# A change to a kernel

A Trainium2 kernel in raw Bass. Each change is traced through the code before it is run; then its result is given, and at the end why.

## The inputs

From the reference program:

~~~python
D_MODEL = 1024
BATCH = 1
SEQ = 1024
DEPTH = 1
DEC_BATCH = 1
DEC_SEQ = 32
PAST_LEN = 128
CHUNK = 64
D_MIX = D_MODEL
HEAD_DIM = 64
ATTN_WIDTH = D_MIX // 2
N_HEADS = ATTN_WIDTH // HEAD_DIM
N_KV_HEADS = 2
GQA_REP = N_HEADS // N_KV_HEADS
WINDOW = 128
WIN_CHUNKS = WINDOW // CHUNK
WIN_KEEP = WINDOW
ATTN_SCALE = HEAD_DIM ** -0.5
NEG_BIG = -1e30
GMLP_WIDTH = D_MIX - ATTN_WIDTH
GMLP_CHUNK = 128
GMLP_GROUPS = 4
GMLP_GROUP_DIM = GMLP_WIDTH // GMLP_GROUPS
Q_COLS = N_HEADS * HEAD_DIM
KV_COLS = N_KV_HEADS * HEAD_DIM
IN_COLS = Q_COLS + 2 * KV_COLS + 2 * GMLP_WIDTH
SPLITS = (Q_COLS, Q_COLS + KV_COLS, Q_COLS + 2 * KV_COLS, Q_COLS + 2 * KV_COLS + GMLP_WIDTH)
D_FF = -(-8 * D_MODEL // (3 * 256)) * 256
kernel_name = "hybrid_swa_sink_gmlp_streaming_step"
_drawn_inputs = setup_inputs
def setup_inputs(seed: int = 0) -> dict:
    key = jax.random.key(seed)
    ks = jax.random.split(key, 20)
    f32 = jnp.float32
    nrm = lambda k, shape, s: (jax.random.normal(k, shape, f32) * s)
    return {
        "x_prompt": nrm(ks[0], (BATCH, SEQ, D_MODEL), 1.0),
        "x_sample": nrm(ks[1], (DEC_BATCH, DEC_SEQ, D_MODEL), 1.0),
        "cache_attn_k": nrm(ks[2], (DEPTH, DEC_BATCH, WIN_KEEP, N_KV_HEADS, HEAD_DIM), 1.0),
        "cache_attn_v": nrm(ks[3], (DEPTH, DEC_BATCH, WIN_KEEP, N_KV_HEADS, HEAD_DIM), 1.0),
        "g_mix": 1.0 + nrm(ks[4], (DEPTH, D_MODEL), 0.05),
        "w_in": nrm(ks[5], (DEPTH, D_MODEL, IN_COLS), D_MODEL ** -0.5),
        "attn_sinks": nrm(ks[6], (DEPTH, N_HEADS), 0.5),
        "gmlp_ln_g": 1.0 + nrm(ks[7], (DEPTH, GMLP_WIDTH), 0.05),
        "gmlp_ln_b": nrm(ks[8], (DEPTH, GMLP_WIDTH), 0.02),
        "gmlp_w_spatial": nrm(ks[9], (DEPTH, GMLP_GROUPS, GMLP_CHUNK, GMLP_CHUNK), GMLP_CHUNK ** -0.5),
        "gmlp_b_spatial": 1.0 + nrm(ks[10], (DEPTH, GMLP_GROUPS, GMLP_CHUNK), 0.1),
        "w_out": nrm(ks[11], (DEPTH, D_MIX, D_MODEL), D_MIX ** -0.5),
        "g_ffn": 1.0 + nrm(ks[12], (DEPTH, D_MODEL), 0.05),
        "w_gate": nrm(ks[13], (DEPTH, D_MODEL, D_FF), D_MODEL ** -0.5),
        "w_up": nrm(ks[14], (DEPTH, D_MODEL, D_FF), D_MODEL ** -0.5),
        "w_down": nrm(ks[15], (DEPTH, D_FF, D_MODEL), D_FF ** -0.5),
        "g_final": 1.0 + nrm(ks[16], (D_MODEL,), 0.05),
    }
def setup_inputs(seed=0):
    import zlib
    import numpy as np
    out = dict(_drawn_inputs(seed))
    spreads = {}
    factors = {'attn_sinks': 8.0, 'gmlp_ln_b': 2.955}
    for name, (base, spread) in spreads.items():
        noise = np.random.default_rng([zlib.crc32(name.encode()), seed]).standard_normal(out[name].shape)
        drawn = base * np.exp(spread * noise) if base else spread * noise
        out[name] = __import__('jax').numpy.asarray(drawn.astype(out[name].dtype))
    for name, factor in factors.items():
        out[name] = (out[name] * factor).astype(out[name].dtype)
    return out
~~~

## The kernel

This version passes the check below. Parts that the changes do not touch are left out, as marked.

~~~python
from contextlib import ExitStack
import concourse.bass as bass
from concourse import mybir
F32 = mybir.dt.float32
F32R = mybir.dt.float32r
ALU = mybir.AluOpType
ACT = mybir.ActivationFunctionType
AX_X = mybir.AxisListType.X
P = 128
D = 1024
SEQ, DEC = 1024, 32
TOK = SEQ + DEC
ROWS = SEQ // P + 1
SAMPLE = ROWS - 1
# ... lines 15 to 17 left out
KT = D // P
DH = 64
N_HEADS = 8
PAIRS = 4
# ... lines 22 to 29 left out
W_A11, W_S2, W_S1, W_S3, W_A12, W_S4, W_A22 = range(PRODUCTS)
X_T3, X_T4, X_T1, X_T2, X_B11, X_B21, X_B22 = range(PRODUCTS)
P1, P6, P5, P7, P2, P3, P4 = range(PRODUCTS)
X_OF = {P1: X_B11, P6: X_T2, P5: X_T1, P7: X_T3, P2: X_B21, P3: X_B22, P4: X_T4}
KH = KT // 2
HALF_W = [256, 272]
HALF_MAX = 272
BANK_1, BANK_6, BANK_A, BANK_B = [2, 4], [3, 5], [0, 6], [1, 7]
STAGES = 7
STAGE_PRODUCT = [P1, P2, P6, P5, P3, P7, P4]
F_B11, F_B21, F_T2, F_T1, F_B22, F_T3, F_T4 = range(STAGES)
PLAIN_OF = {F_B11: (0, 0), F_B21: (1, 0), F_B22: (1, 1)}
T_OF = {F_T1: 0, F_T2: 1, F_T3: 2, F_T4: 3}
A_A11, A_S2, A_S1, A_S4, A_S3, A_A12, A_A22 = range(STAGES)
A_OF = {P1: A_A11, P2: A_A12, P6: A_S2, P5: A_S1, P3: A_S4, P7: A_S3, P4: A_A22}
TILES = 4
GROUP = 2
GROUP_PAIRS = [2, 2, 2, 2, 2, 1]
GROUPS_A_FORM = len(GROUP_PAIRS)
RING = 8
STAGED_FORMS = 3
DOWN_A, DOWN_B = [3, 5, 2, 4], [0, 1, 6, 7]
SAMPLE_BANK = DOWN_B[3]
QUARTERS = [slice(DEC * x, DEC * x + DEC) for x in range(4)]
SAMPLE_TURNS = {(0, 2): 2, (0, 4): 2, (1, 0): 2, (1, 1): 2, (1, 2): 2, (1, 3): 1,
                (3, 0): 2, (3, 2): 2, (3, 4): 2, (4, 0): 2, (4, 2): 2, (4, 3): 1}
RAW_SLOTS = 2
def raws_before(n, g):
    return sum(c for at, c in SAMPLE_TURNS.items() if at < (n, g))
PIECES = 4
LAST_ORDER = [0, 2, 4, 6, 8, 1, 3, 5, 7]
PROJ = [("v", 0), ("g", 0), ("g", 1), ("g", 2), ("g", 3), ("u", 0), ("u", 1),
        ("k", 0), ("q", 0), ("q", 1), ("q", 2), ("q", 3), ("u", 2), ("u", 3)]
LATE_U = 12
PROJ_BLOCKS = [(0, 0), (1, 0), (0, 1), (1, 1), (0, 2), (1, 2)] + [
    (t, b) for t in range(2, len(PROJ)) for b in range(BLOCKS)]
N_PROJ = len(PROJ)
N_BLOCKS = len(PROJ_BLOCKS)
ATTN_BLOCK = PROJ_BLOCKS.index((PROJ.index(("q", 1)), 0))
def proj_bank(n):
    return n % 4 if n < ATTN_BLOCK else n % 2
# ... lines 71 to 84 stand in the diff
         ("block", 3, None), ("evac", 3), ("block", 4, None), ("evac", 4), ("split", 2),
         ("block", 5, None), ("evac", 5), ("split", 3)]
    turn = {("v", 0): 6, ("k", 0): 25}
    turn.update({("g", g): 3 * g + 7 for g in range(GROUPS)})
    w_out_after = {16: 0, 19: 1, 22: 2, 25: 3, 28: 4, 31: 5, 38: 6}
    q1 = PROJ.index(("q", 1))
    for n in range(6, N_BLOCKS):
        t, b = PROJ_BLOCKS[n]
        if q1 <= t < q1 + PAIRS:
            first = 5 * (t - q1) + 2 * b
            s += [("block", n, 0), ("tick", first), ("block", n, 1), ("evac", n)]
            if b < 2:
                s.append(("tick", first + 1))
        elif n == N_BLOCKS - 3:
            s += [("block", n, 0), ("tick", UNITS), ("block", n, 1), ("evac", n), ("tick", UNITS + 1)]
        elif n == N_BLOCKS - 2:
            s += [("block", n, 0), ("tick", UNITS + 2), ("block", n, 1), ("evac", n), ("cat", 0), ("cat", 1)]
        else:
            s.append(("block", n, None))
            if n == 6:
                s.append(("consts",))
            for what, at in turn.items():
                if at == n:
                    s.append(("turn",) + what)
            s.append(("evac", n))
        for g in range(GROUPS):
            if n == 3 * g + 8:
                s.append(("affine", g))
            if n == 3 * g + 11:
                s.append(("mix", g))
        if b == BLOCKS - 1 and t + 2 < N_PROJ:
            s.append(("split", t + 2))
        if b == BLOCKS - 1 and t == LATE_U:
            s.append(("late",))
        if n in w_out_after:
            s.append(("split", UNIT_WOUT + w_out_after[n]))
    s += [("cat", 2), ("split", UNIT_WOUT + 7)]
    for i in range(3, ROWS):
        s.append(("cat", i))
    return s
SCHEDULE = make_schedule()
STAGED = [item[1] for item in SCHEDULE if item[0] == "split"]
PLACE = {unit: n for n, unit in enumerate(STAGED)}
# ... lines 128 to 157 left out
def build(nc, a, o):
    x_rows = [a["x_prompt"][0, P * i:P * i + P, :] for i in range(SAMPLE)] + [a["x_sample"][0]]
    y_rows = [o["y_prompt"][0, P * i:P * i + P, :] for i in range(SAMPLE)] + [o["y_sample"][0]]
    with ExitStack() as ctx:
        def sb(name, shape, dt=F32):
            return ctx.enter_context(nc.sbuf_tensor(name, shape, dt))
        def sem(name):
            return ctx.enter_context(nc.semaphore(name))
        WORK = 15616
        work_at = -(-nc.sbuf_base // 32) * 32
        work = sb("work", [P, WORK])
        trans_at = -(-nc.sbuf_base // 32) * 32
        trans = sb("trans", [P, 2, TOK])
        h_at = -(-nc.sbuf_base // 32) * 32
        h_late = sb("h_late", [P, 2, KT, BLK_W[2]], F32R)
        h_first = sb("h_first", [P, 2, KT, BLK_W[0]], F32R)
        h_mid = sb("h_mid", [P, 2, KT, BLK_W[1]], F32R)
        h_blocks = [h_first, h_mid, h_late]
        wbuf_at = -(-nc.sbuf_base // 32) * 32
        wbuf = sb("wbuf", [P, KT * 2 * D], F32R)
        stage_at = -(-nc.sbuf_base // 32) * 32
        stage = sb("stage", [P, STAGE, D])
        gain = sb("gain", [P, D])
        wsp_at = -(-nc.sbuf_base // 32) * 32
        wsp_t = sb("wsp_t", [P, GROUPS, P])
        bsp = sb("bsp", [P, GROUPS, P])
        ident = sb("ident", [P, P])
        neg_half = sb("neg_half", [P, 9])
        neg_row = sb("neg_row", [1, DH])
        one_row = sb("one_row", [1, DH])
        sumsq = sb("sumsq", [P, 3 * ROWS])
        meansq = sb("meansq", [P, 3 * ROWS])
        rstd = sb("rstd", [P, 3 * ROWS])
        ln_st = sb("ln_st", [P, ROWS, 6])
        ln_mv = sb("ln_mv", [P, ROWS, 2])
        ln_var = sb("ln_var", [P, ROWS])
        ln_rstd = sb("ln_rstd", [P, ROWS])
        sink8 = sb("sink8", [P, N_HEADS])
        sink = sb("sink", [P, PAIRS, 2, 2])
        nsink = sb("nsink", [P, PAIRS, 2, 2])
        smx = sb("smx", [P, 4, 4])
        nmax = sb("nmax", [P, 4, 4])
        sink_in = sb("sink_in", [P, 4, 4])
        sink_exp = sb("sink_exp", [P, 4, 4])
        psums = sb("psums", [P, 4, 4])
# ... lines 203 to 209 stand in the diff
        v_even = work[:, 10528:11552].rearrange("p (i c) -> p i c", i=8)
        v_sample = work[:, 11552:11680]
        kc_t = work[:, 11680:11744]
        ln_g = work[:, 11872:12384]
        ln_b = work[:, 12384:12896]
        vn = work[:, 13312:15616].rearrange("p (s i c) -> p s i c", s=2, i=ROWS)
        wsp = work[:, 13312:13824].rearrange("p (g s) -> p g s", g=GROUPS)
        kc_nat = work[0:DH, 15488:15616]
        probs = work[:, 11872:13408].rearrange("p (s h c) -> p s h c", s=3, h=4)
        probs_t = work[:, 13408:14432].rearrange("p (s h c) -> p s h c", s=2, h=4)
        k_state = work[:, 14432:14688].rearrange("p (s c) -> p s c", s=2)
        w_hl = wbuf[:, :].rearrange("p (s h c) -> p s h c", s=KT, h=2)
        def place(name, shape, at, dt=F32):
            return nc.alloc_sbuf_tensor_at(name, shape, dt, offset=at)
        sample_cat = place("sample_cat", [P, KT, 2, DEC], trans_at, F32R)
        xb = place("xb", [P, KH, P], trans_at + 2048)
        y_ring = [place("y_even", [P, D], work_at + 57344), place("y_odd", [P, D], trans_at + 4096)]
        xn_ffn = place("xn_ffn", [P, D], wsp_at)
        xa = place("xa", [P, KT, P], stage_at)
        t_12 = place("t_12", [P, 2, KH, P], stage_at + 4096)
        t_34 = place("t_34", [P, 2, KH, P], stage_at + 8192)
        t_34_last = place("t_34_last", [P, 2, KH, P], h_at + 1024 + 4 * 2 * KH * PRODUCTS * HALF_W[1])
        xf_at = [work_at, h_at + 1024]
        xf = [place(f"x_forms{j}", [P, PRODUCTS, 2, KH, HALF_W[j]], xf_at[j], F32R) for j in range(2)]
        w_stage = [place("w_stage_even", [P, 2, KT, P], wbuf_at), place("w_stage_odd", [P, 2, KT, P], wbuf_at + 16384)]
        w_sums = place("w_sums", [P, 4, KH, P], wbuf_at + 8192)
        wf = place("w_forms", [P, PRODUCTS, 2, KH, P], wbuf_at + 24576, F32R)
        cc = [place("ffn_blocks_even", [P, 2, 4, HALF_MAX], wbuf_at + 53248),
              place("ffn_blocks_odd", [P, 2, 4, HALF_MAX], stage_at)]
        act_sum = [place("act_sums_0", [P, 4, 2 * P], work_at + 57344), place("act_sums_1", [P, 4, 2 * P], wsp_at)]
        t_raw = place("t_raw", [P, 2, 2, P], stage_at + 8704)
        t_out = [place("t_out_even", [P, 4, P], trans_at), place("t_out_odd", [P, 4, P], trans_at + 2048)]
        pu = place("ffn_u", [P, 2, HALF_MAX], wbuf_at + 61952)
        pq = place("ffn_q", [P, 2, 2, HALF_MAX], trans_at + 4096)
        w_dn = [place(f"w_dn_{x}", [P, 2, GROUP, 512], wbuf_at + 8192 * x, F32R) for x in range(RING)]
        x_dn_at = [h_at + x for x in (18432, 26624, 34816, 0, 44544, 52736, 9728)] + [stage_at]
        x_dn = [place(f"x_dn_{x}", [P, 2, GROUP, 512], x_dn_at[x], F32R) for x in range(RING)]
        wd_in = [place(f"wd_in_{x}", [P, GROUP, 512], work_at + y) for x, y in enumerate((32768, 36864, 16384))]
        xd_in = [place(f"xd_in_{x}", [P, GROUP, 512], work_at + y) for x, y in enumerate((24576, 28672, 20480))]
        sample_in = [place("sample_in_even", [P, CHUNKS, DEC], h_at + 8192),
                     place("sample_in_odd", [P, CHUNKS, DEC], h_at + 43008)]
# ... lines 251 to 292 left out
        turned = sem("turned")
# ... lines 294 to 410 left out
        def unit_shape(u):
            j, rows = unit_of(u)
            return (j, P, 2, P) if len(rows) == 2 else (j, DEC, 1, DEC + DH)
# ... lines 414 to 423 left out
        def squares(r):
            b = 2 + 2 * (r % 2)
            return ps[row_parts(tile_of(r)), b:b + 2, :].rearrange("p b c -> p (b c)")
        def tile_finished(eng, n, t):
            if t == TILES - 1:
                eng.wait_ge(group_done, groups_with(n, GROUPS_A_FORM - 1))
            else:
                eng.wait_ge(tile_done, (TILES - 1) * n + t + 1)
        @block.sync
        def _(sp):
            w_in = a["w_in"][0].rearrange("(k p) c -> p k c", p=P)
            w_out = a["w_out"][0]
            w_gate = a["w_gate"][0].rearrange("(k p) c -> p k c", p=P)
            w_up = a["w_up"][0].rearrange("(k p) c -> p k c", p=P)
            w_down = a["w_down"][0].rearrange("(f p) c -> p f c", p=P)
            act_rows = act_scratch.ap().rearrange("n p t -> p n t")
            act_pairs = act_scratch.ap().rearrange("(c x) p t -> p x c t", x=STAGES)
            t_rows = t_scratch.ap().rearrange("(x c) p t -> p c x t", x=4)
            t_pairs = t_scratch.ap().rearrange("(x c) p t -> p x c t", x=4)
            def columns(dst, landed, w, c0):
                dst = dst.rearrange("p (k c) -> p k c", k=KT)
                for h in range(2):
                    sp.dma_start(dst[:, 4 * h:4 * h + 4, :],
                                 w[:, 4 * h:4 * h + 4, bass.ds(c0, P)]).then_inc(landed, 16)
            def load_unit(n):
                if PLACE[n] >= STAGE:
                    sp.wait_ge(split_lo, PLACE[n] - STAGE + 1)
                dst, landed = unit_stage(n), stage_landed[PLACE[n] % STAGE]
                if n < N_PROJ:
                    kind, j = PROJ[n]
                    if kind == "q":
                        d3 = dst.rearrange("p (k c) -> p k c", k=KT)
                        for h in range(2):
                            c0 = Q0 + DH * (j + 4 * h)
                            sp.dma_start(d3[:, :, DH * h:DH * h + DH],
                                         w_in[:, :, c0:c0 + DH]).then_inc(landed, 16)
                    else:
                        c0 = {"k": K0, "v": V0, "u": U0, "g": G0}[kind] + P * j
                        columns(dst, landed, w_in, c0)
                else:
                    k = n - UNIT_WOUT
                    for h in range(2):
                        r0 = DH * (k + 4 * h) if k < PAIRS else P * k + DH * h
                        sp.dma_start(dst[DH * h:DH * h + DH, :], w_out[r0:r0 + DH, :]).then_inc(landed, 16)
            def load_rows(i):
                if i >= 4:
# ... lines 470 to 477 stand in the diff
            load_unit(1)
            sp.dma_start(wsp, a["gmlp_w_spatial"][0].rearrange("g t s -> t g s")).then_inc(wsp_landed, 16)
            load_rows(4)
            load_rows(5)
            load_unit(2)
            load_rows(6)
            load_rows(7)
            load_rows(8)
            sp.dma_start(ln_g, a["gmlp_ln_g"][0].partition_broadcast(P)).then_inc(small_landed, 16)
            sp.dma_start(ln_b, a["gmlp_ln_b"][0].partition_broadcast(P)).then_inc(small_landed, 16)
            sp.dma_start(bsp[:, :, :], a["gmlp_b_spatial"][0].partition_broadcast(P)).then_inc(small_landed, 16)
            sp.dma_start(kc_nat, a["cache_attn_k"][0, 0, DH:P].rearrange("t h d -> t (h d)")).then_inc(cache_landed, 16)
            sp.dma_start(v_sample[DEC:DEC + DH, :],
                         a["cache_attn_v"][0, 0, DH:P].rearrange("t h d -> t (h d)")).then_inc(cache_landed, 16)
            load_unit(3)
            sp.dma_start(sink8[:, :], a["attn_sinks"][0].partition_broadcast(P)).then_inc(sink_landed, 16)
            sp.wait_ge(xn_ready, ROWS)
            sp.dma_start(gain[:, :], a["g_ffn"][0].partition_broadcast(P)).then_inc(gain_landed, 16)
            for name, cache in (("state_attn_k_sample", "cache_attn_k"), ("state_attn_v_sample", "cache_attn_v")):
                sp.dma_start(o[name][0, 0, 0:P - DEC], a[cache][0, 0, DEC:P]).then_inc(states_out, 16)
            g_state_after = {8: 0, 9: 1, 10: 2, 12: 3}
            for n in range(4, UNIT_FFN):
                load_unit(STAGED[n])
                if n == 7:
                    sp.wait_ge(side_freed, SIDE[("turn", "v", 0, 2)] + 1)
                    sp.dma_start(o["state_attn_v_prompt"][0, 0].rearrange("t h d -> t (h d)"),
                                 v_nat[:, 7, :]).then_inc(v_state_out, 16)
                    sp.dma_start(o["state_attn_v_sample"][0, 0, P - DEC:P].rearrange("t h d -> t (h d)"),
                                 v_sample[0:DEC, :]).then_inc(v_state_out, 16)
                if n in g_state_after:
                    g = g_state_after[n]
                    sp.wait_ge(vn_ready, ROWS * (g + 1))
                    sp.dma_start(o["state_gmlp_v_sample"][0, 0, :, P * g:P * g + P],
                                 vn[0:DEC, g % 2, SAMPLE, :]).then_inc(g_state_out[g % 2], 16)
                if n == 16:
                    sp.wait_ge(side_freed, SIDE[("turn", "k", 0, 0)] + 1)
                    sp.dma_start(o["state_attn_k_prompt"][0, 0].rearrange("t h d -> t (h d)"),
                                 k_state[:, 0, :]).then_inc(k_state_out, 16)
                    sp.dma_start(o["state_attn_k_sample"][0, 0, P - DEC:P].rearrange("t h d -> t (h d)"),
                                 k_state[0:DEC, 1, :]).then_inc(k_state_out, 16)
            sp.wait_ge(attn_ready, UNITS)
# ... lines 519 to 602 left out
            def load_w(k):
# ... lines 604 to 614 left out
                dst = wd_in[k % STAGED_FORMS][:, 0:pairs, :]
                sp.dma_start(dst, src).then_inc(wd_in_landed[k % STAGED_FORMS], 16)
            def load_x(k):
# ... lines 618 to 624 left out
                dst = xd_in[k % STAGED_FORMS][:, 0:pairs, :]
                sp.dma_start(dst, act_pairs[:, form, c0:c0 + pairs, :]).then_inc(xd_in_landed[k % STAGED_FORMS], 16)
# ... lines 627 to 667 left out
                            load_raw(r)
                    load_w(GROUPS_A_FORM * n + g)
                    load_x(GROUPS_A_FORM * n + g)
                for r in range(raws_before(n - 1, 4), raws_before(n, 0)):
                    load_raw(r)
                if n in (2, 4, 5):
                    for k in ((0, 1) if n == 2 else (2, 3) if n == 4 else (4, 5)):
                        load_resid(k)
            load_resid(6)
            load_resid(7)
            for r in range(2 * ROWS, 3 * ROWS):
                i = tile_of(r)
                sp.wait_ge(xn_ready, r + 1)
                sp.dma_start(y_rows[i], y_acc_row(i)).then_inc(y_out, 16)
            sp.wait_ge(states_out, 32)
            sp.wait_ge(y_out, 16 * ROWS)
        @block.gpsimd
        def _(pool):
            nc.gpsimd.memset(ident[:, :], 0.0).then_inc(pool_consts, 1)
            nc.gpsimd.memset(neg_half[:, :], -0.5).then_inc(pool_consts, 1)
            nc.gpsimd.memset(neg_row[:, :], NEG_BIG).then_inc(pool_consts, 1)
            nc.gpsimd.memset(one_row[:, :], 1.0).then_inc(pool_consts, 1)
            nc.gpsimd.memset(ln_mv[:, :, :], 1.0).then_inc(pool_consts, 1)
            pool.wait_ge(pool_consts, 5)
            nc.gpsimd.affine_select(out=ident[:, :], in_=ident[:, :], compare_op=ALU.not_equal, fill=1.0,
                                    base=0, pattern=[[-1, P]], channel_multiplier=1).then_inc(pool_consts, 1)
            def root(r):
                rows = row_parts(tile_of(r))
                col = slice(r, r + 1)
                if r >= 1:
                    pool.wait_ge(rstd_ready, r)
                if r == ROWS:
                    pool.wait_ge(ln_rstd_ready, GROUPS)
                pool.wait_ge(sumsq_ready, r + 1)
                nc.gpsimd.tensor_scalar(meansq[rows, col], sumsq[rows, col], 1.0 / D, 1e-6,
                                        ALU.mult, ALU.add).then_inc(meansq_ready, 1)
                pool.wait_ge(meansq_ready, r + 1)
                nc.gpsimd.tensor_tensor(rstd[rows, col], meansq[rows, col], neg_half[rows, 0:1],
                                        ALU.pow).then_inc(rstd_ready, 1)
            for item in SCHEDULE:
                if item[0] == "front":
# ... lines 709 to 715 stand in the diff
                                            pattern=[[0, GROUPS], [-1, P]],
                                            channel_multiplier=1).then_inc(tril_ready, 1)
                if item[0] == "turn" and item[1] == "g":
                    g = item[2]
                    pool.wait_ge(ln_aggr, ROWS * (g + 1))
                    if g == 0:
                        pool.wait_ge(rstd_ready, ROWS)
                    else:
                        pool.wait_ge(ln_rstd_ready, g)
                    nc.gpsimd.tensor_scalar(ln_var[:, :], ln_mv[:, :, 1], 1e-5, 1.0,
                                            ALU.add, ALU.mult).then_inc(ln_var_ready, 1)
                    pool.wait_ge(ln_var_ready, g + 1)
                    nc.gpsimd.tensor_tensor(ln_rstd[:, :], ln_var[:, :], neg_half[:, :],
                                            ALU.pow).then_inc(ln_rstd_ready, 1)
            def weight_sums(c, q):
                gate, up = w_stage[q][:, 0, :, :], w_stage[q][:, 1, :, :]
                a11, a12, a21, a22 = gate[:, 0:KH, :], gate[:, KH:KT, :], up[:, 0:KH, :], up[:, KH:KT, :]
                s1, s2, s3, s4 = [w_sums[:, x, :, :] for x in range(4)]
                s = 2 * c + q
                pool.wait_ge(w_landed[q], 64 * c + 64)
                if isinstance(s, int) and s == 0:
                    pool.wait_ge(wout_unit_done, 2)
                else:
                    pool.wait_ge(w_form_lo, PRODUCTS * s - PRODUCTS + (W_S4 + 1))
                nc.gpsimd.tensor_tensor(s1, a21, a22, ALU.add).then_inc(w_sum_1, 1)
                pool.wait_ge(w_sum_1, s + 1)
                nc.gpsimd.tensor_tensor(s2, s1, a11, ALU.subtract).then_inc(w_sums_ready, 1)
                nc.gpsimd.tensor_tensor(s3, a11, a21, ALU.subtract).then_inc(w_sums_ready, 1)
                pool.wait_ge(w_sums_ready, 3 * s + 1)
                nc.gpsimd.tensor_tensor(s4, a12, s2, ALU.subtract).then_inc(w_sums_ready, 1)
            for i in range(ROWS):
                if i == SAMPLE:
                    weight_sums(0, 0)
                root(ROWS + i)
            weight_sums(0, 1)
            def act_sums(c):
                for j in range(2):
                    a11, a21, a12, a22 = [cc[q][:, j, x, 0:2 * P] for q in range(2) for x in (2, 3)]
                    s2, s1, s4, s3 = [act_sum[j][:, x, :] for x in range(4)]
                    pool.wait_ge(hidden_ready, 4 * c + (2 + j + 1))
                    if not isinstance(c, int) or c >= 1:
# ... lines 757 to 814 left out
                pool.wait_ge(c22_u_added, t + 1)
                nc.gpsimd.tensor_tensor(y_odd[:, t, 512:D], y_odd[:, t, 512:D], r[:, 512:D],
                                        ALU.add).then_inc(resid_used, 1)
            for t in range(TILES):
                resid_even(t)
            for t in range(TILES):
                resid_odd(t)
            for i in range(ROWS):
                root(2 * ROWS + i)
        @block.tensor
        def _(pe):
            mm, turn = nc.tensor.matmul, nc.tensor.transpose
            def three_passes(out, w_pair, x_pair, first, last, onto=False):
                (wh, wl), (xh, xl) = w_pair, x_pair
                mm(out, wh, xh, start=first, stop=False, skip_group_check=onto)
                mm(out, wh, xl, start=False, stop=False, skip_group_check=onto)
                return mm(out, wl, xh, start=False, stop=last, skip_group_check=onto)
            def row_products(i, x_pair, x_both, w, b, first, last):
                for h in range(2):
                    w_hi, w_lo = [w[:, p, 512 * h:512 * h + 512] for p in range(2)]
                    if i != SAMPLE:
                        x_hi, x_lo = x_pair
                        t = three_passes(ps[:, b + h, :], (x_hi, x_lo), (w_hi, w_lo), first, last)
                    else:
                        out = ps[0:2 * DEC, b + h, :]
                        mm(out, x_both, w_hi, start=first, stop=False)
                        t = mm(out, x_both, w_lo, start=False, stop=last)
                return t
            def norm_back(r):
                i = r % ROWS
                rows, n = row_parts(i), (P if i != SAMPLE else DEC)
                pe.wait_ge(xn_ready, r + 1)
                if r == 0:
                    pe.wait_ge(pool_consts, 6)
                if 2 <= r < ROWS:
                    pe.wait_ge(lo_ready, r - 1)
                if r == ROWS:
                    pe.wait_ge(attn_ready, UNITS)
                if r >= ROWS + 2:
                    pe.wait_ge(plain_lo, i - 1)
# ... lines 855 to 861 stand in the diff
            def proj_block(n, half):
                t, b = PROJ_BLOCKS[n]
                if half != 1:
                    if b == 0:
                        pe.wait_ge(split_lo, PLACE[t] + 1)
                    if t < 2:
                        pe.wait_ge(lo_ready, 3 * (b + 1))
                    if n >= 4:
                        pe.wait_ge(proj_evac, bank_blocks_before(n))
                hi, lo = unit_parts(t)
                width = BLK_W[b]
                for k in (range(KT) if half is None else range(4 * half, 4 * half + 4)):
                    w = [x[:, P * k:P * k + P] for x in (hi, lo)]
                    last = three_passes(ps[:, proj_bank(n), 0:width], w,
                                        (h_blocks[b][:, 0, k, :], h_blocks[b][:, 1, k, :]), k == 0, k == KT - 1)
                if half != 0:
                    last.then_inc(proj_done, 1)
            def side_bank(item):
                m = SIDE[item]
                if m == 0:
                    pe.wait_ge(lo_ready, ROWS)
                if m >= 4:
                    pe.wait_ge(side_freed, m - 3)
                return ps[:, 4 + m % 4, :]
            def consts():
                out = side_bank(("consts", "tril"))
                pe.wait_ge(tril_ready, 1)
                for g in range(GROUPS):
                    t = turn(out[:, P * g:P * g + P], wsp[:, g, :], ident[:, :])
                t.then_inc(side_done, 1)
                out = side_bank(("consts", "cache"))
                pe.wait_ge(cache_landed, 32)
                turn(out[:, 0:DH], kc_nat, ident[0:DH, 0:DH]).then_inc(side_done, 1)
            def turn_tile(kind, j):
                if kind == "k":
                    pe.wait_ge(proj_evac, last_block(PROJ.index(("k", 0))))
                    out = side_bank(("turn", "k", 0, 0))
                    turn(out[:, 0:P], k_t[:, row_tokens(7)], ident[:, :])
                    turn(out[0:DEC, P:2 * P], k_t[:, row_tokens(SAMPLE)], ident[:, :]).then_inc(side_done, 1)
                    return
                t_in = PROJ.index((kind, j))
# ... lines 903 to 920 left out
            def scores(u):
                j, rows = unit_of(u)
# ... lines 923 to 928 left out
                for x, i in enumerate(rows):
# ... lines 930 to 947 left out
            def turn_probs(u):
                j, rows = unit_of(u)
# ... lines 950 to 952 left out
                for x, i in enumerate(rows):
# ... lines 954 to 961 left out
            def probs_v(u):
                j, rows = unit_of(u)
# ... lines 964 to 968 left out
                for x, i in enumerate(rows):
# ... lines 970 to 1007 left out
            for item in SCHEDULE:
                kind = item[0]
                if kind == "back":
# ... lines 1011 to 1114 left out
                    pe.wait_ge(c12_ready, 2 * STEPS)
                    for x in range(2):
                        pe.wait_ge(sample_landed[x], 16)
                if r == CHUNKS:
                    pe.wait_ge(u2_down, TILES)
                pe.wait_ge(raw_landed[r % RAW_SLOTS], 16 * (r // RAW_SLOTS + 1))
                for e in range(2):
                    last = mm(ps[QUARTERS[(2 * c + e) % 4], SAMPLE_BANK, :], sample_in[e][:, c, :],
                              raw[r % RAW_SLOTS][:, e, :], start=c < 2, stop=c >= CHUNKS - 2)
                last.then_inc(raw_used, 1)
            for n in range(STAGES - 1):
                for g in range(GROUPS_A_FORM):
                    for t in range(TILES):
                        down_group(n, g, t)
                    for r in range(raws_before(n, g), raws_before(n, g + 1)):
                        down_sample(r)
            for t in range(TILES):
                for g in range(GROUPS_A_FORM):
                    down_group(STAGES - 1, g, t)
        @block.scalar
        def _(act):
            def norm_front(r):
                i = tile_of(r)
                rows = row_parts(i)
                if r < ROWS:
                    act.wait_ge(x_landed[i % 4], 16 * (i // 4 + 1))
                    src = xin[rows, i % 4, :]
                elif r < 2 * ROWS:
                    act.wait_ge(y_added, i + 1)
                    src = y_row(i)
                else:
                    act.wait_ge(c12_added, TILES)
                    act.wait_ge(sumsq_ready, r - 1)
                    if i == SAMPLE:
                        act.wait_ge(sample_added, 2)
                    elif i % 2 == 0:
                        act.wait_ge(resid_used, i // 2 + 1)
                        act.wait_ge(c12_added, i // 2 + 1)
                    else:
                        act.wait_ge(resid_used, TILES + i // 2 + 1)
                        act.wait_ge(c21_added, i // 2 + 1)
# ... lines 1156 to 1166 stand in the diff
                i = r % ROWS
                n = P if i != SAMPLE else DEC
                act.wait_ge(turned, r + 1)
                nc.scalar.copy(h_tile(i)[:, 0, :, :], turned_pair(r)[:, :, 0:n]).then_inc(hi_ready, 1)
            def split(n):
                unit_landed(act, n)
                if 2 <= n < N_PROJ:
                    act.wait_ge(proj_done, last_block(n - 2))
                if n == UNIT_WOUT + 6:
                    act.wait_ge(proj_done, last_block(N_PROJ - 2))
                if n == UNIT_WOUT + 7:
                    act.wait_ge(proj_done, last_block(N_PROJ - 1))
                nc.scalar.copy(unit_parts(n)[0], unit_stage(n)).then_inc(split_hi, 1)
            def evacuate(n):
                t, b = PROJ_BLOCKS[n]
                kind, j = PROJ[t]
                cols = block_tokens(b)
                act.wait_ge(proj_done, n + 1)
                src = ps[:, proj_bank(n), 0:BLK_W[b]]
                if kind in "vgu" and b == 0 and trans_user_before(t) is not None:
                    before = trans_user_before(t)
                    bk, bj = PROJ[before]
                    if bk == "u":
                        act.wait_ge(m_ready, BLOCKS * (bj + 1))
                    else:
                        act.wait_ge(side_done, SIDE[("turn", bk, bj, 2)] + 1)
                if kind == "k":
                    out = nc.scalar.copy(k_t[:, cols], src)
                elif kind == "q":
                    out = nc.scalar.copy(cat[:, j, cols], src)
                elif kind == "v" or t == LATE_U:
                    out = nc.scalar.copy(trans[:, t % 2, cols], src)
                else:
                    out = nc.scalar.activation(trans[:, t % 2, cols], src, ACT.Gelu)
                out.then_inc(proj_evac, 1)
            def late_gelu():
                act.wait_ge(proj_evac, last_block(LATE_U))
                nc.scalar.activation(trans[:, LATE_U % 2, :], trans[:, LATE_U % 2, :],
                                     ACT.Gelu).then_inc(late_gelu_done, 1)
            def tick(u):
                if u >= UNITS:
# ... lines 1208 to 1228 left out
            for item in SCHEDULE:
                kind = item[0]
                if kind == "front":
                    norm_front(item[1])
                elif kind == "back":
                    norm_back(item[1])
                elif kind == "split":
                    split(item[1])
# ... lines 1237 to 1248 left out
            def turned_half(v):
                i = min(v, SAMPLE)
                act.wait_ge(turned, ROWS + i + 1)
# ... lines 1252 to 1424 left out
            def copy_out(n, t):
                dst, copied = {0: (du[:, t, :], u_copied), 1: (y_even[:, t, 0:512], c11_ready),
# ... lines 1427 to 1430 left out
                    for x in range(2):
                        act.wait_ge(t_stored[x], 32 * CHUNKS)
                nc.scalar.copy(dst, ps[:, DOWN_A[t], :]).then_inc(copied, 1)
            last = STEPS - 1
            copy_p1(last, 0)
            copy_p1(last, 1)
            copy_p57(last, 0)
            copy_p57(last, 1)
            form_hi(0, 0)
            form_hi(0, 1)
            silu_c11(last, 1, 0)
            silu_c11(last, 1, 1)
            form_hi(0, 2)
            form_hi(0, 3)
            silu_c12(last, 1, 0)
            silu_c12(last, 1, 1)
            form_hi(0, 4)
            form_hi(0, 5)
            for n in range(STAGES - 1):
                for g in range(GROUPS_A_FORM):
                    form_hi(n + 1, g)
                if n in (0, 1, 3):
                    for t in range(TILES):
                        copy_out(n, t)
            for i in range(ROWS):
                norm_front(2 * ROWS + i)
        @block.vector
        def _(dve):
            def low(out, x, hi):
                return nc.vector.tensor_tensor(out, x, hi.bitcast(F32), ALU.subtract)
            nc.vector.memset(v_even[DH:P, 0, :], 0.0).then_inc(v_even_zero, 1)
            def sinks():
                dve.wait_ge(sink_landed, 16)
                by_pair = sink8[:, :].rearrange("p (h j) -> p j h", h=2)
                for x in range(2):
                    nc.vector.tensor_copy(sink[:, :, :, x], by_pair).then_inc(sinks_ready, 1)
                    nc.vector.tensor_scalar(nsink[:, :, :, x], by_pair, -1.0, None, ALU.mult).then_inc(sinks_ready, 1)
            def norm_front(r):
                i = tile_of(r)
                rows = row_parts(i)
                src = xin[rows, i % 4, :] if r < ROWS else y_row(i) if r < 2 * ROWS else y_acc_row(i)
# ... lines 1472 to 1478 stand in the diff
            def norm_back(r):
                i = r % ROWS
                n = P if i != SAMPLE else DEC
                dve.wait_ge(hi_ready, r + 1)
                h = h_tile(i)
                low(h[:, 1, :, :], turned_pair(r)[:, :, 0:n], h[:, 0, :, :]).then_inc(lo_ready, 1)
            def split(n):
                dve.wait_ge(split_hi, PLACE[n] + 1)
                hi, lo = unit_parts(n)
                low(lo, unit_stage(n), hi).then_inc(split_lo, 1)
            def side(item):
                m = SIDE[item]
                dve.wait_ge(side_done, m + 1)
                return ps[:, 4 + m % 4, :]
            def consts():
                src = side(("consts", "tril"))
                nc.vector.tensor_copy(wsp_t[:, :, :], src.rearrange("p (g s) -> p g s", g=GROUPS)).then_inc(side_freed, 1)
                src = side(("consts", "cache"))
                nc.vector.tensor_copy(kc_t, src[:, 0:DH]).then_inc(side_freed, 1)
            def turn_tile(kind, g):
                if kind == "k":
                    src = side(("turn", "k", 0, 0))
                    for x in range(2):
                        dve.wait_ge(g_state_out[x], 32)
                    nc.vector.tensor_copy(k_state[:, 0, :], src[:, 0:P]).then_inc(v_copied, 1)
                    nc.vector.tensor_copy(k_state[0:DEC, 1, :], src[0:DEC, P:2 * P]).then_inc(side_freed, 1)
                    return
                if kind == "v":
                    for sub in range(2):
                        src = side(("turn", "v", 0, sub)).rearrange("p (i c) -> p i c", i=4)
                        i0 = 4 * sub
                        nc.vector.tensor_copy(v_nat[:, i0:i0 + 4, :], src).then_inc(v_copied, 1)
                        nc.vector.tensor_copy(v_even[0:DH, i0:i0 + 4, :], src[0:DH, :, :]).then_inc(v_copied, 1)
                        n = 4 - sub
                        nc.vector.tensor_copy(v_even[DH:P, i0 + 1:i0 + 1 + n, :],
                                              src[DH:P, 0:n, :]).then_inc(side_freed, 1)
                    src = side(("turn", "v", 0, 2))
                    nc.vector.tensor_copy(v_sample[0:DEC, :], src[0:DEC, 0:P]).then_inc(side_freed, 1)
                    return
                if g == 0:
                    dve.wait_ge(small_landed, 48)
# ... lines 1520 to 1522 left out
                for sub in range(3):
                    src = side(("turn", "g", g, sub))
                    rows = part_rows(sub)
                    n = P if sub < 2 else DEC
                    for x, i in enumerate(rows):
                        nc.vector.bn_stats(ln_st[0:n, i, :], src[0:n, P * x:P * x + P]).then_inc(ln_stats, 1)
                    for i in rows:
                        dve.wait_ge(ln_stats, ROWS * g + i + 1)
                        nc.vector.bn_aggr(ln_mv[0:n, i, :], ln_st[0:n, i, :]).then_inc(ln_aggr, 1)
                    for x, i in enumerate(rows):
                        dve.wait_ge(ln_aggr, ROWS * g + i + 1)
                        nc.vector.scalar_tensor_tensor(
                            out=vn[0:n, g % 2, i, :], in0=src[0:n, P * x:P * x + P],
                            scalar=ln_mv[0:n, i, 0:1], in1=ln_g[0:n, P * g:P * g + P],
                            op0=ALU.subtract, op1=ALU.mult).then_inc(side_freed if i == rows[-1] else ln_centred, 1)
# ... lines 1538 to 1545 left out
            def mix(g):
                for sub in range(3):
                    src = side(("mix", g, sub))
                    if sub < 2:
                        dst = cat[:, PAIRS + g, 512 * sub:512 * sub + 512].rearrange("p (i t) -> p i t", i=4)
                        nc.vector.tensor_tensor(dst, src.rearrange("p (i t) -> p i t", i=4),
# ... lines 1552 to 1595 left out
            def probs_out(u):
# ... lines 1597 to 1599 left out
                dst = probs_t[0:keys, u % 2, :, :].rearrange("p (h x) c -> p h x c", h=2)[:, :, 0:tiles, 0:n]
                nc.vector.tensor_copy(dst, src).then_inc(probs_t_ready, 1)
            def attn_out(u):
                j, rows = unit_of(u)
                dve.wait_ge(pv_done, u + 1)
                t0, t1 = row_tokens(rows[0]).start, row_tokens(rows[-1]).stop
# ... lines 1606 to 1621 left out
            def banks(rows, b):
                return ps[rows, b:b + 2, :].rearrange("p b c -> p (b c)")
# ... lines 1624 to 1634 left out
            for item in SCHEDULE:
                kind = item[0]
                if kind == "front":
                    norm_front(item[1])
                elif kind == "back":
                    norm_back(item[1])
                elif kind == "split":
                    split(item[1])
# ... lines 1643 to 1901 left out
~~~

## The check

Each version is built for the chip and then run in the instruction-level simulator with its race detector on. The run must end, and the outputs must be finite and agree with the reference within bounds. A version can fail by a data race, a semaphore race, a deadlock, NaN or inf, wrong values, a read of memory that it has not written, or a refusal by the build. The simulator fills memory that was never written with NaN and refuses most reads of bytes that still belong to an earlier tile.

## Change 1, to the kernel above

~~~diff
--- before.py
+++ after.py
@@ -71,14 +71,15 @@
 def bank_blocks_before(n):
     return n - 3 if n < ATTN_BLOCK else n - 1
 STAGE = 3
+XN_SLOTS = 4
 UNIT_WOUT = N_PROJ
 UNIT_FFN = UNIT_WOUT + KT
 UNITS = 5 * PAIRS
 def last_block(t):
     return max(n for n, (tt, _) in enumerate(PROJ_BLOCKS) if tt == t) + 1
 def make_schedule():
-    s = [("front", 0), ("front", 1), ("back", 0), ("front", 2), ("split", 0), ("back", 1),
-         ("front", 3), ("back", 2), ("split", 1), ("front", 4), ("back", 3), ("front", 5),
+    s = [("front", 0), ("front", 1), ("front", 2), ("back", 0), ("back", 1), ("split", 0),
+         ("back", 2), ("front", 3), ("split", 1), ("front", 4), ("back", 3), ("front", 5),
          ("block", 0, 0), ("back", 4), ("front", 6), ("block", 0, 1), ("back", 5), ("front", 7),
          ("evac", 0), ("block", 1, 0), ("back", 6), ("front", 8), ("block", 1, 1), ("back", 7),
          ("evac", 1), ("block", 2, 0), ("back", 8), ("block", 2, 1), ("evac", 2),
@@ -203,7 +204,7 @@
         denom = sb("denom", [P, 4, 4])
         rden = sb("rden", [P, 4, 4])
         cat = work[:, 0:8448].rearrange("p (k t) -> p k t", k=8)
-        xn = work[:, 0:2048].rearrange("p (s c) -> p s c", s=2)
+        xn = work[:, 0:4096].rearrange("p (s c) -> p s c", s=XN_SLOTS)
         xin = work[:, 4224:4224 + 4096].rearrange("p (s c) -> p s c", s=4)
         k_t = work[:, 8448:9504]
         v_nat = work[:, 9504:10528].rearrange("p (i c) -> p i c", i=8)
@@ -470,8 +471,8 @@
                     sp.wait_ge(xn_ready, i - 3)
                 sp.dma_start(xin[row_parts(i), i % 4, :], x_rows[i]).then_inc(x_landed[i % 4], 16)
             load_rows(0)
+            load_rows(1)
             sp.dma_start(gain[:, :], a["g_mix"][0].partition_broadcast(P)).then_inc(gain_landed, 16)
-            load_rows(1)
             load_rows(2)
             load_unit(0)
             load_rows(3)
@@ -709,7 +710,7 @@
                     if item == ("front", 4):
                         pool.wait_ge(tril_ready, 1)
                     root(item[1])
-                if item == ("back", 2):
+                if item == ("split", 1):
                     pool.wait_ge(wsp_landed, 16)
                     pool.wait_ge(rstd_ready, 4)
                     nc.gpsimd.affine_select(out=wsp, in_=wsp, compare_op=ALU.is_ge, fill=0.0, base=0,
@@ -855,7 +856,7 @@
                     if i % 2 == 1:
                         pe.wait_ge(t_2_ready, i // 2)
                 out = turned_pair(r)
-                src = xn[rows, i % 2, :] if r < ROWS else xn_ffn[rows, :]
+                src = xn[rows, i % XN_SLOTS, :] if r < ROWS else xn_ffn[rows, :]
                 for k in range(KT):
                     t = turn(out[:, k, 0:n], src[:, P * k:P * k + P], ident[rows, rows])
                 t.then_inc(turned, 1)
@@ -1156,11 +1157,11 @@
                     src = y_acc_row(i)
                 if r == ROWS:
                     act.wait_ge(cat_lo, ROWS)
-                if 2 <= r < ROWS:
-                    act.wait_ge(turned, r - 1)
+                if XN_SLOTS <= r < ROWS:
+                    act.wait_ge(turned, r - XN_SLOTS + 1)
                 if ROWS < r < 2 * ROWS:
                     act.wait_ge(turned, r)
-                dst = xn[rows, i % 2, :] if r < ROWS else xn_ffn[rows, :] if r < 2 * ROWS else squares(r)
+                dst = xn[rows, i % XN_SLOTS, :] if r < ROWS else xn_ffn[rows, :] if r < 2 * ROWS else squares(r)
                 nc.scalar.activation(dst, src, ACT.Square,
                                      accum_out=sumsq[rows, r:r + 1]).then_inc(sumsq_ready, 1)
             def norm_back(r):
@@ -1472,7 +1473,7 @@
                 if r % ROWS == 0:
                     dve.wait_ge(gain_landed, 16 * (r // ROWS + 1))
                 dve.wait_ge(rstd_ready, r + 1)
-                dst = xn[rows, i % 2, :] if r < ROWS else xn_ffn[rows, :] if r < 2 * ROWS else src
+                dst = xn[rows, i % XN_SLOTS, :] if r < ROWS else xn_ffn[rows, :] if r < 2 * ROWS else src
                 nc.vector.scalar_tensor_tensor(out=dst, in0=src, scalar=rstd[rows, r:r + 1],
                                                in1=gain[rows, :], op0=ALU.mult,
                                                op1=ALU.mult).then_inc(xn_ready, 1)
~~~

### Trace

1. The hunks, in order.
 - `XN_SLOTS = 4` is a new module constant, above `build`. `make_schedule` reorders its first nine items, up to `("front", 4)`.
 - `xn` grows from work columns 0:2048 in 2 slots to 0:4096 in 4 slots.
 - SP issues row 1 before `gain`; `gain_landed` and `x_landed[1]` are concerned.
 - Pool's `affine_select` on `wsp` moves from item `("back", 2)` to `("split", 1)`; `tril_ready`, `wsp_landed` and `rstd_ready` are concerned.
 - PE `norm_back` reads slot `i % XN_SLOTS`.
 - ACT `norm_front` waits for `turned >= r - XN_SLOTS + 1` from r = 4, in place of `turned >= r - 1` from r = 2.
 - DVE `norm_front` writes slot `i % XN_SLOTS`.

2. Shape and space. 4096 columns over s = 4 give 1024 per slot, which is D. `work` has 15616 columns, so no allocation grows. `xin` starts at column 4224, which leaves 128 columns free after `xn`. All three users of `xn` (ACT Square, DVE multiply, PE transpose) switch to the same modulus. Operand kinds, partitions and dtypes stay as they were.

3. Does any other view share columns 2048:4096? `cat` is 0:8448 with 1056 columns per k, so `cat[:, 0..3]` now covers all four slots. The printed writers of those rows are `nc.scalar.copy(cat[:, j, cols], src)` for q. Each such evacuation follows `act.wait_ge(proj_done, n + 1)` on a matmul that PE issues after `("back", 8)`, and the Trainium skill's tensor-engine page states that MATMULs start and complete in program order. ACT's own `norm_back(8)` also waits for `turned >= 9`. All xn reads are therefore over, and the DVE writes came before those reads through `xn_ready`. `mix` writes rows from PAIRS up, columns 4224 onward, outside the new slots. `k_t`, `v_nat` and the rest start at 8448. Placed tensors at `work_at` such as `xf[0]` and `wd_in` carry FFN data, much later.

4. Slot reuse by hand.
 - r = 0, 1, 2, 3 take slots 0 to 3, with no earlier user, so no wait is needed.
 - r = 4 takes slot 0: the wait is `turned >= 1`, which is transpose 0 done.
 - r = 5 waits for 2, r = 7 waits for 4 (slot 3, row 3).
 - r = 8 waits for 5 (slot 0, row 4). It writes 32 partitions only, and PE reads `xn[rows, ...]` with the same 32.

 `turned` is incremented by the last transpose of a row, after all eight reads. The ACT Square into the slot is thus ordered behind PE, and behind the earlier DVE write since PE waited for `xn_ready`. The DVE overwrite waits for `rstd_ready >= r + 1`, which Pool raises only after `sumsq_ready >= r + 1`, which ACT raises on finishing the Square. Chain complete, no off-by-one.

5. What else did the removed wait hold back? For r = 2, ACT previously waited for `turned >= 1`. Its Square reads `xin` slot 2 and writes `xn` slot 2 and `sumsq` column 2. `x_landed[2] >= 16` guards the source. The `xin` refill waits for `xn_ready >= i - 3`: row 4 after DVE consumed row 0, row 8 after row 4. DVE finishing row 0 implies ACT read it, by the chain of step 4. Nothing here leaned on `turned`.

6. Semaphore counts. `x_landed[0]` receives rows 0, 4, 8; each later DMA is issued only after the ACT wait on the former passed, so its partial increments cannot meet an older wait. The other three slots follow the same rule. `gain_landed` has its second DMA behind `sp.wait_ge(xn_ready, ROWS)`, while DVE waits for 16 before its r = 0 multiply. Moving row 1 ahead of gain changes neither. `hi_ready`, `lo_ready`, `turned` and `xn_ready` still climb in row order, because fronts and backs each stay in row order.

7. Could Pool deadlock? In the new order the list is front 0, 1, 2, back 0, 1, split 0, back 2, front 3, split 1, front 4. At `("split", 1)` Pool has issued roots 0 to 3, so `rstd_ready` reaches 4. At the old place, `("back", 2)`, only three roots would precede the wait for 4, a self-deadlock; the move avoids it. The item occurs once. Next, `("front", 4)` waits for `tril_ready >= 1`, already issued. `wsp_landed` comes from an SP DMA ahead of `load_rows(4)`; rows 0 to 3 and units 0 and 1 have no wait before it (PLACE 0 and 1 are below STAGE 3).

8. Could the others deadlock? ACT: fronts 0, 1, 2 need only rows landed. Back 0 needs `turned >= 1`; PE needs `xn_ready >= 1` and `pool_consts >= 6`, both independent of ACT's later work. DVE: fronts 0 to 2 need roots 0 to 2, whose sums ACT issued before its first back. Then DVE back 0 takes `hi_ready >= 1` and gives `lo_ready` 1, which PE back 2 needs (`lo_ready >= r - 1`). ACT back 2 waits for `turned >= 3`, available without front 3. DVE back 2 follows, then front 3, whose row DMA is free. Front 4 on ACT needs `turned >= 1`, long met.

9. SP tail of the prologue: row 5 needs `xn_ready >= 2`, row 6 needs 3, row 7 needs 4, row 8 needs 5. DVE fronts 0 to 4 need no row beyond 4, so each is met. `load_unit(3)` needs `split_lo >= 1`, from split 0. `STAGED` still begins 0, 1, 2, 3, so PLACE and the stage slots keep their values. No cycle appears.

10. PSUM. The body of `turned_pair` is left out, but back r still waits for `lo_ready >= r - 1`, and the order of backs is unchanged. The first block, `("block", 0, 0)`, still follows back 3 and waits for `lo_ready >= 3` and `split_lo >= 1`. The Square of early rows goes to SBUF, so it adds no bank access. Splits 0 and 1 read stage slots behind `unit_landed`, untouched.

11. Pool neighbours of the moved `affine_select`: before it `rstd_ready >= 4` shows root 3 complete, and after it root 4 waits for `tril_ready`. PE's use in `consts` waits for `tril_ready` as well. `wsp` at 13312:13824 is outside the enlarged `xn`. `vn` shares those bytes, but the first `vn` write comes at a `turn g` item far later, and its order against `consts` is not altered.

12. Weighing. No printed line gives a fault. The riskiest new access is ACT's Square of row 4 or 8 into slot 0, closed by `act.wait_ge(turned, r - XN_SLOTS + 1)`; the second is the moved triangle mask, closed by four roots now preceding it. The version is expected to pass with unchanged arithmetic.

Verdict before the run: it passes the check (chance of passing: 94 in 100).

### Result

The version passed the check. It also gave the right result on a Trainium2 chip.

## Why change 1 passed

A near version deadlocked:

~~~text
DeadlockException: Deadlock detected!
simulate(): machine quiescent with 19 timeline(s) still parked — deadlock:
  core 0 I-125: parked on SemWait { wait: SyncWait { sync_type: semaphore, id: 127, ant_name: Some("xn_ready"), wait_mode: sem_ge_imm, wait_value: Some(4), wait_reg: None }, receive_overhead_ns: 0 }
  core 0 I-1336: parked on SemWait { wait: SyncWait { sync_type: semaphore, id: 127, ant_name: Some("xn_ready"), wait_mode: sem_ge_imm, wait_value: Some(4), wait_reg: None }, receive_overhead_ns: 12 }
[cut]
~~~

From that version to this one:

~~~diff
--- before.py
+++ after.py
@@ -711,5 +711,5 @@
                         pool.wait_ge(tril_ready, 1)
                     root(item[1])
-                if item == ("back", 2):
+                if item == ("split", 1):
                     pool.wait_ge(wsp_landed, 16)
                     pool.wait_ge(rstd_ready, 4)
~~~

The easiest place to break was the Pool queue. The new schedule puts `("back", 2)` before `("front", 3)`, yet the `affine_select` on `wsp` waits with `pool.wait_ge(rstd_ready, 4)`. The fourth increment comes from `root(3)`, which Pool itself issues at `("front", 3)`. With `if item == ("split", 1):` roots 0 to 3 precede the wait.

The near version kept `if item == ("back", 2):`. Only three roots were issued there, so Pool waited for its own later instruction. DVE's `norm_front(3)` waits for `rstd_ready` 4, so `xn_ready` stayed at 3. The message shows two waits parked at `xn_ready >= 4`; likely they are SP's `load_rows(7)`, with `i - 3` = 4, and PE's `norm_back(3)`, with `r + 1` = 4. The Pool wait is not among the lines left uncut. The rule comes from the code: a wait cannot be met by an increment that sits later on the same in-order queue.

The slots hold as well. ACT waits for `turned` at `r - XN_SLOTS + 1`: 1 for row 4 and 5 for row 8, the last transpose of the slot's former row.

The trace in hindsight. The forecast was right. Step 7 decided it: three roots at the old place, four at the new one, against a wait for 4. The near run confirms that reasoning. Recounted against the code: slot waits 1, 2, 4, 5 for rows 4, 5, 7, 8; SP waits 2, 3, 4, 5 for rows 5 to 8; `load_unit(3)` at `split_lo` 1; 128 free columns below `xin`. Step 10 touched the left-out body of `turned_pair`, and rested on the unchanged order of backs. Steps 3 and 11 rely on early `cat` and `vn` writers, some of whose lines are left out. The passing run leaves no simulator doubt open on these.

To carry over. When a schedule list that several engines walk is reordered, recount for each wait hung on an item how many of the needed increments that same queue has already issued at the new position.
